# A change to a kernel

A Trainium2 kernel in Tile. Each change is traced through the code before it is run; then its result is given, and at the end why.

## The inputs

From the reference program:

~~~python
D_MODEL = 1024
BATCH = 1
SEQ = 256
DEPTH = 2
D_MIX = D_MODEL
D_POOL = D_MIX // 2
D_HGRN = D_MIX - D_POOL
POOL_WINDOWS = (2, 4, 8, 16)
N_POOL_GROUPS = len(POOL_WINDOWS)
POOL_GROUP_DIM = D_POOL // N_POOL_GROUPS
HGRN_HEADS = 4
HGRN_HEAD_DIM = D_HGRN // HGRN_HEADS
CHUNK = 64
D_IN = D_POOL + 4 * D_HGRN
D_FF = ((8 * D_MODEL // 3 + 127) // 128) * 128
ALPHA = (2.0 * DEPTH) ** 0.25
BETA = (8.0 * DEPTH) ** -0.25
LN_EPS = 1e-5
RMS_EPS = 1e-6
kernel_name = "macaron_pool_hgrn2_deepnorm_hybrid"
_drawn_inputs = setup_inputs
def setup_inputs(seed: int = 0) -> dict:
    key = jax.random.key(seed)
    ks = jax.random.split(key, 16)
    nrm = jax.random.normal
    f32 = jnp.float32
    x = nrm(ks[0], (BATCH, SEQ, D_MODEL), f32)
    w_in = nrm(ks[1], (DEPTH, D_MODEL, D_IN), f32) * D_MODEL ** -0.5
    pool_w = nrm(ks[2], (DEPTH, N_POOL_GROUPS, POOL_GROUP_DIM, POOL_GROUP_DIM), f32) * POOL_GROUP_DIM ** -0.5
    pool_scale = 1.0 + 0.02 * nrm(ks[3], (DEPTH, D_POOL), f32)
    lb_param = 0.5 * nrm(ks[4], (DEPTH, D_HGRN), f32)
    hgrn_norm_g = 1.0 + 0.02 * nrm(ks[5], (DEPTH, HGRN_HEAD_DIM), f32)
    w_out = nrm(ks[6], (DEPTH, D_MIX, D_MODEL), f32) * (D_MIX ** -0.5 * BETA)
    ffn1_gate = nrm(ks[7], (DEPTH, D_MODEL, D_FF), f32) * D_MODEL ** -0.5
    ffn1_up = nrm(ks[8], (DEPTH, D_MODEL, D_FF), f32) * D_MODEL ** -0.5
    ffn1_down = nrm(ks[9], (DEPTH, D_FF, D_MODEL), f32) * (D_FF ** -0.5 * BETA)
    ffn2_gate = nrm(ks[10], (DEPTH, D_MODEL, D_FF), f32) * D_MODEL ** -0.5
    ffn2_up = nrm(ks[11], (DEPTH, D_MODEL, D_FF), f32) * D_MODEL ** -0.5
    ffn2_down = nrm(ks[12], (DEPTH, D_FF, D_MODEL), f32) * (D_FF ** -0.5 * BETA)
    ln_g = 1.0 + 0.02 * nrm(ks[13], (DEPTH, 3, D_MODEL), f32)
    ln_b = 0.02 * nrm(ks[14], (DEPTH, 3, D_MODEL), f32)
    return {"x": x, "w_in": w_in, "pool_w": pool_w, "pool_scale": pool_scale, "lb_param": lb_param,
            "hgrn_norm_g": hgrn_norm_g, "w_out": w_out, "ffn1_gate": ffn1_gate, "ffn1_up": ffn1_up,
            "ffn1_down": ffn1_down, "ffn2_gate": ffn2_gate, "ffn2_up": ffn2_up, "ffn2_down": ffn2_down,
            "ln_g": ln_g, "ln_b": ln_b}
def setup_inputs(seed=0):
    import zlib
    import numpy as np
    out = dict(_drawn_inputs(seed))
    spreads = {}
    factors = {'pool_scale': 8.0, 'hgrn_norm_g': 8.0}
    for name, (base, spread) in spreads.items():
        noise = np.random.default_rng([zlib.crc32(name.encode()), seed]).standard_normal(out[name].shape)
        drawn = base * np.exp(spread * noise) if base else spread * noise
        out[name] = __import__('jax').numpy.asarray(drawn.astype(out[name].dtype))
    for name, factor in factors.items():
        out[name] = (out[name] * factor).astype(out[name].dtype)
    return out
~~~

## The kernel

This version passes the check below.

~~~python
from contextlib import ExitStack
import numpy as np
import concourse.bass as bass
import concourse.tile as tile
from concourse import mybir
from concourse.masks import make_identity
from concourse._compat import with_exitstack
F32 = mybir.dt.float32
F32R = mybir.dt.float32r
U8 = mybir.dt.uint8
AF = mybir.ActivationFunctionType
ALU = mybir.AluOpType
PSUM = bass.MemoryType.PSUM
P = 128
D = 1024
S = 256
DEPTH = 2
KT = D // P
DFF = 2816
GW = 256
NG = DFF // GW
NB = 5
NH = 4
ET = 1024
ALPHA = (2.0 * DEPTH) ** 0.25
LN_EPS = 1e-5
RMS_EPS = 1e-6
LEVELS = (128, 64, 32, 16, 8, 4, 2)
WINDOWS = (2, 4, 8, 16)
WOUT_ORDER = (4, 5, 6, 7, 0, 1, 2, 3)
TINY = 2.0 ** -60
NEG = -1e30
RAW, NW, NX, ND = 5, 8, 2, 5
AHEAD = 400
class Later:
    def __init__(self):
        self.clock, self.count, self.queue = 0, 0, []
    def __call__(self, slots, fn):
        self.queue.append((self.clock + slots, self.count, fn))
        self.count += 1
    def run(self, until):
        while self.queue:
            item = min(self.queue, key=lambda q: q[:2])
            if item[0] > until:
                return
            self.queue.remove(item)
            item[2]()
    def tick(self):
        self.clock += 1
        self.run(self.clock)
    def wait(self, ready):
        while not ready():
            item = min(self.queue, key=lambda q: q[:2])
            self.queue.remove(item)
            item[2]()
@with_exitstack
def trunk(ctx: ExitStack, tc: tile.TileContext, t, out: bass.AP):
    nc = tc.nc
    pool = lambda name, bufs, **kw: ctx.enter_context(tc.tile_pool(name=name, bufs=bufs, **kw))
    cp = pool("const", 1)
    rawp = pool("raw", RAW)
    wp = pool("w", NW)
    xp = pool("x", 3)
    xtp = pool("xt", 3)
    sp = pool("small", 2)
    gbp = pool("gb", 1)
    psa = pool("psa", 4, space=PSUM)
    psg = pool("psg", 2, space=PSUM)
    pst = pool("pst", 2, space=PSUM)
    ctx.enter_context(tc.manual_schedule(engines={mybir.EngineType.PE}))
    later = Later()
    def scoped(name):
        p = tc.tile_pool(name=name, bufs=1, side="right", reuse_waits="tile")
        return p, p.__enter__()
    def mm3(ps, lh, ll, wh, wl, start, stop):
        nc.tensor.matmul(ps, lh, wh, start=start, stop=False)
        nc.tensor.matmul(ps, lh, wl, start=False, stop=False)
        nc.tensor.matmul(ps, ll, wh, start=False, stop=stop)
        later.tick()
    def halves(dst_h, dst_l, src):
        nc.scalar.copy(dst_h, src)
        nc.vector.tensor_tensor(dst_l, src, dst_h.bitcast(F32), ALU.subtract)
    def weight(src, p=None, name="w", bufs=NW, cuts=1):
        p = p or wp
        raw = rawp.tile([P, ET], F32, name="raw")
        wh = p.tile([P, ET], F32R, name=name + "h", bufs=bufs)
        wl = p.tile([P, ET], F32R, name=name + "l", bufs=bufs)
        for c in range(cuts):
            cs = slice(c * ET // cuts, (c + 1) * ET // cuts)
            nc.sync.dma_start(raw[:, cs], src[:, cs])
            halves(wh[:, cs], wl[:, cs], raw[:, cs])
        return wh, wl
    x, xT = [None, None], [None, None]
    class Transposed:
        def __init__(self, nat, slots):
            self.h = xtp.tile([P, KT, P], F32R, name="xth")
            self.l = xtp.tile([P, KT, P], F32R, name="xtl")
            self.nat, self.done = nat, 0
            for n in slots:
                later(n, self.part)
        def part(self):
            c = self.done
            pt = pst.tile([P, 4, P], F32, name="pt")
            for k in range(4):
                nc.tensor.transpose(pt[:, k, :], self.nat[:, (4 * c + k) * P:(4 * c + k + 1) * P], ident)
            halves(self.h[:, 4 * c:4 * c + 4, :], self.l[:, 4 * c:4 * c + 4, :], pt)
            self.done = c + 1
    def project(hf, ps, ws):
        xt = xT[hf]
        for kt in range(KT):
            later.wait(lambda: xt.done > kt // 4)
            wh, wl = ws[kt // 2]
            cs = slice((kt % 2) * 512, (kt % 2) * 512 + 512)
            mm3(ps, xt.h[:, kt, :], xt.l[:, kt, :], wh[:, cs], wl[:, cs], kt == 0, kt == KT - 1)
    def load_x(hf):
        x[hf] = xp.tile([P, D], F32, name="x")
        for c in range(2):
            cs = slice(c * 512, c * 512 + 512)
            nc.sync.dma_start(x[hf][:, cs], t["x"][hf * P:(hf + 1) * P, cs])
    load_x(0)
    ident = cp.tile([P, P], F32, name="ident")
    make_identity(nc, ident)
    neghalf = cp.tile([P, NH], F32, name="neghalf")
    nc.gpsimd.memset(neghalf, -0.5)
    cumM = cp.tile([P, 9, P], F32R, name="cumM")
    masks = cp.tile([P, 896], U8, name="masks")
    dmask = cp.tile([P, 512], U8, name="dmask")
    bands = cp.tile([P, 3, 4, P], F32, name="bands")
    pscale = cp.tile([P, DEPTH, 4], F32, name="pscale")
    la = cp.tile([P, 512], F32, name="la")
    lm = cp.tile([P, 512], F32, name="lm")
    def load_consts():
        for j in range(2):
            n = 4 + j
            cm = rawp.tile([P, n, P], F32, name="raw", padded_shape=[P, 5, P])
            nc.sync.dma_start(cm, t["cumM"][:, 4 * j:4 * j + n, :])
            nc.scalar.copy(cumM[:, 4 * j:4 * j + n, :], cm)
        for dst, src, n in ((masks, t["masks"], 896), (dmask, t["dmask"], 512)):
            st = rawp.tile([P, n], F32, name="raw")
            nc.sync.dma_start(st, src)
            nc.vector.tensor_copy(dst, st)
        nc.sync.dma_start(bands, t["bands"])
        nc.sync.dma_start(pscale, t["pscale"])
    def load_gb(l, i):
        g = gbp.tile([P, D], F32, name="lng")
        b = gbp.tile([P, D], F32, name="lnb")
        nc.sync.dma_start(g, t["ln_g"][l, i:i + 1, :].to_broadcast([P, D]))
        nc.sync.dma_start(b, t["ln_b"][l, i:i + 1, :].to_broadcast([P, D]))
        return g, b
    def layer_norm(hf, accs, scale, gb, last=False):
        z = xp.tile([P, D], F32, name="x")
        st = sp.tile([P, 2, 6], F32, name="st")
        mv = sp.tile([P, 2], F32, name="mv")
        rs = sp.tile([P, 1], F32, name="rs")
        for c in range(2):
            cs = slice(c * 512, c * 512 + 512)
            nc.vector.scalar_tensor_tensor(z[:, cs], accs[c], scale, x[hf][:, cs], ALU.mult, ALU.add)
            nc.vector.bn_stats(st[:, c, :], z[:, cs])
        nc.vector.bn_aggr(mv, st.rearrange("p a b -> p (a b)"))
        nc.vector.tensor_scalar_add(rs, mv[:, 1:2], LN_EPS / ALPHA ** 2)
        nc.gpsimd.tensor_tensor(rs, rs, neghalf[:, 0:1], ALU.pow)
        for c in range(2):
            cs = slice(c * 512, c * 512 + 512)
            nc.vector.scalar_tensor_tensor(z[:, cs], z[:, cs], mv[:, 0:1], gb[0][:, cs], ALU.subtract, ALU.mult)
            nc.vector.scalar_tensor_tensor(z[:, cs], z[:, cs], rs, gb[1][:, cs], ALU.mult, ALU.add)
            if last:
                nc.sync.dma_start(out[hf * P:(hf + 1) * P, cs], z[:, cs])
        x[hf] = z
        if not last:
            xT[hf] = Transposed(z, (13, 14))
    class FFN:
        def __init__(self, l, w, ln_i, last, held=None):
            self.gu_src, self.dn_src, self.last = t["gu"][l, w], t["dn"][l, w], last
            self.held = held or scoped("ffn")
            self.p = self.held[1]
            self.accs = [None, None]
            self.gw, self.dw, self.ht = {}, {}, {}
            self.ln = (l, ln_i)
            self.gb = None
            self.n = 0
        def weights(self, g, cuts=1):
            ws = []
            for kq in range(4):
                extra = self.n % (NW + NX) >= NW
                ws.append(weight(self.gu_src[g, kq], *((self.p, "wx", NX) if extra else (wp, "w", NW)), cuts))
                self.n += 1
            self.gw[g] = ws
        def G(self, g, hf):
            if g not in self.gw:
                self.weights(g)
            ps = psg.tile([P, 2 * GW], F32, name="gu")
            project(hf, ps, self.gw[g])
            if g not in self.dw:
                self.dw[g] = [weight(self.dn_src[2 * g + i], self.p, "d", ND) for i in range(2)]
            sil = self.p.tile([P, GW], F32, name="sil", bufs=2)
            hn = self.p.tile([P, GW], F32, name="hn", bufs=2)
            with tc.high_priority(offset=AHEAD):
                nc.scalar.activation(sil, ps[:, 0:GW], AF.Silu)
                nc.vector.tensor_tensor(hn, sil, ps[:, GW:2 * GW], ALU.mult)
            later(2 if g == NG - 1 and hf == 1 else 6, lambda: self.T(g, hf, hn))
        def T(self, g, hf, hn):
            pt = pst.tile([P, 2, P], F32, name="pt")
            for i in range(2):
                nc.tensor.transpose(pt[:, i, :], hn[:, i * P:(i + 1) * P], ident)
            hth = self.p.tile([P, 2, P], F32R, name="hth", bufs=2)
            htl = self.p.tile([P, 2, P], F32R, name="htl", bufs=2)
            with tc.high_priority(offset=AHEAD):
                halves(hth, htl, pt)
            self.ht[g, hf] = (hth, htl)
        def D(self, g, hf):
            later.wait(lambda: (g, hf) in self.ht)
            hth, htl = self.ht[g, hf]
            if g == 0:
                self.accs[hf] = [psa.tile([P, 512], F32, name="acc") for _ in range(2)]
            if self.gb is None:
                self.gb = load_gb(*self.ln)
            dw = self.dw[g]
            for c in range(2):
                cs = slice(c * 512, c * 512 + 512)
                for i in range(2):
                    mm3(self.accs[hf][c], hth[:, i, :], htl[:, i, :], dw[i][0][:, cs], dw[i][1][:, cs],
                        g == 0 and i == 0, g == NG - 1 and i == 1)
            if g == NG - 1:
                layer_norm(hf, self.accs[hf], 0.5 / ALPHA, self.gb, self.last)
        def run(self):
            G, D = self.G, self.D
            G(0, 0)
            G(1, 0)
            D(0, 0)
            G(0, 1)
            D(1, 0)
            for s in range(2, NG):
                G(s, 0)
                D(s - 2, 1)
                G(s - 1, 1)
                D(s, 0)
            G(NG - 1, 1)
            D(NG - 2, 1)
            D(NG - 1, 1)
    def lower_bounds():
        pr = rawp.tile([P, 2, 512], F32, name="raw")
        for i in range(2):
            nc.sync.dma_start(pr[:, i, :], t["lb"][i:i + 1, :].to_broadcast([P, 512]))
        p0, p1 = pr[:, 0, :], pr[:, 1, :]
        m, r = la, lm
        nc.vector.tensor_tensor(m, p0, p1, ALU.max)
        for p in (p0, p1):
            nc.vector.tensor_tensor(p, p, m, ALU.subtract)
            nc.scalar.activation(p, p, AF.Exp)
        nc.vector.tensor_tensor(m, p0, p1, ALU.add)
        nc.vector.reciprocal(r, m)
        for p in (p0, p1):
            nc.vector.tensor_tensor(p, p, r, ALU.mult)
        nc.vector.tensor_tensor(p1, p0, p1, ALU.add)
        nc.vector.tensor_tensor(p1, p1, p0, ALU.subtract)
        nc.vector.tensor_scalar(p0, p1, -1.0, 1.0, ALU.mult, ALU.add)
        for dst, v in ((m, p1), (r, p0)):
            nc.vector.tensor_scalar_max(dst, v, TINY)
            nc.scalar.activation(dst, dst, AF.Ln)
            nc.vector.tensor_scalar(v, v, 0.0, NEG, ALU.is_le, ALU.mult)
            nc.vector.tensor_tensor(dst, dst, v, ALU.add)
    def log_sigmoid(dst, src, tmp):
        nc.scalar.activation(tmp, src, AF.Abs)
        nc.scalar.activation(tmp, tmp, AF.Exp, scale=-1.0)
        nc.scalar.activation(tmp, tmp, AF.Ln, bias=1.0)
        nc.vector.scalar_tensor_tensor(dst, src, 0.0, tmp, ALU.min, ALU.subtract)
    def mixer(l, before):
        win = t["win"][l]
        W = {}
        def block(b, hf):
            if b not in W:
                W[b] = [weight(win[b, kq]) for kq in range(4)]
            ps = psg.tile([P, 512], F32, name="gu")
            project(hf, ps, W[b])
            return ps
        before.held[0].__exit__(None, None, None)
        guard, mp = scoped("mix")
        ps_f0 = block(0, 0)
        tc.keep_in_program_order(nc.scalar.preload_act_table_set("natural_log_exp_and_others"))
        if l == 0:
            load_consts()
        pw = mp.tile([P, 4, P], F32, name="pw")
        nc.sync.dma_start(pw, t["pw"][l])
        gn = mp.tile([P, P], F32, name="gn")
        nc.sync.dma_start(gn, t["gn"][l:l + 1, :].to_broadcast([P, P]))
        lf, kn, qn, v, sg, u, mt = ([None, None] for _ in range(7))
        kT, qT, A256, Pm, P01 = [None, None], [None, None], [None, None], [None, None], [None]
        def mixed(hf):
            mt[hf] = (xtp.tile([P, KT, P], F32R, name="xth"), xtp.tile([P, KT, P], F32R, name="xtl"))
            return mt[hf]
        def post_f(hf, ps):
            f = mp.tile([P, 512], F32, name="tA", bufs=2)
            nc.scalar.copy(f, ps)
            tmp = mp.tile([P, 512], F32, name="tB", bufs=2)
            ls = mp.tile([P, 512], F32, name="tC", bufs=2)
            log_sigmoid(ls, f, tmp)
            if l > 0:
                nc.vector.tensor_tensor(ls, ls, lm, ALU.add)
            kn[hf] = mp.tile([P, 512], F32, name="kn")
            nc.vector.tensor_tensor(f, ls, f, ALU.subtract)
            nc.scalar.activation(kn[hf], f, AF.Exp)
            if l > 0:
                nc.vector.tensor_tensor(tmp, ls, la, ALU.subtract)
                nc.vector.tensor_tensor(ls, ls, la, ALU.max)
                nc.scalar.activation(tmp, tmp, AF.Abs)
                nc.scalar.activation(tmp, tmp, AF.Exp, scale=-1.0)
                nc.scalar.activation(tmp, tmp, AF.Ln, bias=1.0)
                nc.vector.tensor_tensor(ls, ls, tmp, ALU.add)
            lh = mp.tile([P, 512], F32R, name="lh", bufs=2)
            ll = mp.tile([P, 512], F32R, name="ll", bufs=2)
            halves(lh, ll, ls)
            lf[hf] = (lh, ll)
            def go():
                kT[hf] = flip(kn[hf], "kT")
            later(13, go)
        def flip(nat, name):
            pt = pst.tile([P, NH, P], F32, name="pt")
            for h in range(NH):
                nc.tensor.transpose(pt[:, h, :], nat[:, h * P:(h + 1) * P], ident)
            o = mp.tile([P, NH, P], F32, name=name)
            nc.vector.tensor_copy(o, pt)
            return o
        def post_q(hf, ps):
            A256[hf] = mp.tile([P, NH, P], F32, name=f"A{hf}")
            q = mp.tile([P, 512], F32, name="tA", bufs=2)
            nc.scalar.activation(q, ps, AF.Copy, scale=float(P) ** -0.5)
            def go():
                qT[hf] = flip(q, "qT")
                later(4, lambda: diagonal(hf))
                for h in range(NH):
                    later(2 + 2 * h, lambda h=h: decays(hf, h))
                later(10, lambda: grams(hf, 0))
                later(15, lambda: grams(hf, 1))
                if hf == 1:
                    later(20, cross)
            later(3, go)
        def diagonal(hf):
            Pm[hf] = mp.tile([P, NH, P], F32, name="Pm", bufs=2)
            nc.gpsimd.memset(Pm[hf], 0.0)
            pd = psa.tile([P, NH, P], F32, name="acc")
            for h in range(NH):
                nc.tensor.matmul(pd[:, h, :], kT[hf][:, h, :], qT[hf][:, h, :], start=True, stop=True)
            nc.vector.copy_predicated(Pm[hf], dmask.rearrange("p (h t) -> p h t", h=NH), pd)
        Es = [[None, None], [None, None]]
        def order(hf):
            return ([0, 1, 2, 3, 5, 6, 7], 4) if hf == 0 else ([0, 1, 2, 3, 4, 5, 6], 7)
        def decays(hf, h):
            lh, ll = lf[hf]
            hp, j = h // 2, h % 2
            if j == 0:
                Es[hf][hp] = mp.tile([P, 2, 8, P], F32, name="E", bufs=2)
            E = Es[hf][hp]
            hs = slice(h * P, (h + 1) * P)
            for c in range(2):
                pe = psa.tile([P, 4, P], F32, name="acc")
                m0 = 4 * c + c * hf
                nc.tensor.matmul(pe, lh[:, hs], cumM[:, m0:m0 + 4, :], start=True, stop=False)
                nc.tensor.matmul(pe, ll[:, hs], cumM[:, m0:m0 + 4, :], start=False, stop=True)
                nc.scalar.activation(E[:, j, 4 * c:4 * c + 4, :], pe, AF.Exp)
            if j == 0:
                return
            pairs = slice(2 * hp, 2 * hp + 2)
            idx, x256 = order(hf)
            for i in range(7):
                B = LEVELS[i]
                half = B // 2
                view = lambda a: a.rearrange("p j (n b) -> p j n b", b=B)
                e = view(E[:, :, idx[i], :])
                for src, sl in ((kT, slice(0, half)), (qT, slice(half, B))):
                    s_ = view(src[hf][:, pairs, :])
                    nc.vector.tensor_tensor(e[:, :, :, sl], e[:, :, :, sl], s_[:, :, :, sl], ALU.mult)
            nc.vector.tensor_tensor(A256[hf][:, pairs, :], E[:, :, x256, :],
                                    (kT if hf == 0 else qT)[hf][:, pairs, :], ALU.mult)
        def grams(hf, hp):
            E = Es[hf][hp]
            pairs = slice(2 * hp, 2 * hp + 2)
            idx, x256 = order(hf)
            for n in range(0, 7, 4):
                ps = psa.tile([P, 4, 2, 64], F32, name="acc")
                levels = range(n, min(n + 4, 7))
                view = lambda a, B: a.rearrange("p j (n b) -> p j n b", b=B)
                for i in levels:
                    B = LEVELS[i]
                    e = view(E[:, :, idx[i], :], B)
                    for j in range(2):
                        nc.tensor.matmul(ps[:, i - n, j, :], E[:, j, idx[i], :], e[:, j, :, B // 2:B],
                                         start=True, stop=True)
                for i in levels:
                    B = LEVELS[i]
                    nc.vector.copy_predicated(
                        view(Pm[hf][:, pairs, :], B)[:, :, :, B // 2:B],
                        masks[:, i * P:(i + 1) * P].rearrange("p (j n b) -> p j n b", j=2, b=B // 2),
                        ps[:, i - n].rearrange("p j (n b) -> p j n b", b=B // 2))
        def cross():
            px = psa.tile([P, NH, P], F32, name="acc")
            for h in range(NH):
                nc.tensor.matmul(px[:, h, :], A256[0][:, h, :], A256[1][:, h, :], start=True, stop=True)
            P01[0] = mp.tile([P, NH, P], F32, name="P01")
            nc.scalar.copy(P01[0], px)
        def post_v(hf, ps):
            v[hf] = mp.tile([P, 512], F32, name="v", bufs=2)
            nc.scalar.copy(v[hf], ps)
        def post_g(hf, ps):
            g = mp.tile([P, 512], F32, name="tA", bufs=2)
            nc.scalar.copy(g, ps)
            tmp = mp.tile([P, 512], F32, name="tB", bufs=2)
            s_ = mp.tile([P, 512], F32, name="sg", bufs=2)
            log_sigmoid(s_, g, tmp)
            nc.scalar.activation(s_, s_, AF.Exp)
            nc.vector.tensor_tensor(s_, s_, g, ALU.mult)
            for h in range(NH):
                nc.gpsimd.tensor_tensor(s_[:, h * P:(h + 1) * P], s_[:, h * P:(h + 1) * P], gn, ALU.mult)
            sg[hf] = s_
            later(7, lambda: output(hf))
        def output(hf):
            po = psa.tile([P, NH, P], F32, name="acc")
            for h in range(NH):
                hs = slice(h * P, (h + 1) * P)
                nc.tensor.matmul(po[:, h, :], Pm[hf][:, h, :], v[hf][:, hs], start=True, stop=hf == 0)
                if hf == 1:
                    nc.tensor.matmul(po[:, h, :], P01[0][:, h, :], v[0][:, hs], start=False, stop=True)
            sq = mp.tile([P, NH, P], F32, name="tB", bufs=2)
            nc.scalar.activation(sq, po, AF.Square)
            ms = sp.tile([P, NH], F32, name="ms")
            nc.vector.tensor_reduce(ms, sq, mybir.AxisListType.X, ALU.add)
            nc.vector.tensor_scalar(ms, ms, 1.0 / P, RMS_EPS, ALU.mult, ALU.add)
            nc.gpsimd.tensor_tensor(ms, ms, neghalf, ALU.pow)
            y = mp.tile([P, NH, P], F32, name="y", bufs=2)
            for h in range(NH):
                nc.vector.scalar_tensor_tensor(y[:, h, :], po[:, h, :], ms[:, h:h + 1],
                                               sg[hf][:, h * P:(h + 1) * P], ALU.mult, ALU.mult)
            def go():
                mixed(hf)
                pt = pst.tile([P, NH, P], F32, name="pt")
                for h in range(NH):
                    nc.tensor.transpose(pt[:, h, :], y[:, h, :], ident)
                halves(mt[hf][0][:, 4:8, :], mt[hf][1][:, 4:8, :], pt)
                ready[hf] += 1
            later(9, go)
        ready = [0, 0]
        def post_u(hf, ps):
            u[hf] = mp.tile([P, 512], F32, name="u", bufs=2)
            nc.scalar.copy(u[hf], ps)
            def pooled():
                pp = pst.tile([P, 4, P], F32, name="pt")
                for g in range(4):
                    gs = slice(g * P, (g + 1) * P)
                    if hf == 0:
                        nc.tensor.matmul(pp[:, g, :], u[0][:, gs], bands[:, 0, g, :], start=True, stop=True)
                    else:
                        nc.tensor.matmul(pp[:, g, :], u[1][:, gs], bands[:, 1, g, :], start=True, stop=False)
                        nc.tensor.matmul(pp[:, g, :], u[0][:, gs], bands[:, 2, g, :], start=False, stop=True)
                pl = mp.tile([P, 4, P], F32, name="pl")
                nc.scalar.copy(pl, pp)
                later(4, lambda: mapped(pl))
            def mapped(pl):
                py = pst.tile([P, 4, P], F32, name="pt")
                for g in range(4):
                    nc.tensor.matmul(py[:, g, :], pw[:, g, :], pl[:, g, :], start=True, stop=True)
                yt = mp.tile([P, 4, P], F32, name="yt")
                for g in range(4):
                    nc.vector.tensor_scalar_mul(yt[:, g, :], py[:, g, :], pscale[:, l, g:g + 1])
                halves(mt[hf][0][:, 0:4, :], mt[hf][1][:, 0:4, :], yt)
                ready[hf] += 1
            later(3, pooled)
        post_f(0, ps_f0)
        post_q(0, block(1, 0))
        post_f(1, block(0, 1))
        post_q(1, block(1, 1))
        for b, post in ((2, post_v), (3, post_g), (4, post_u)):
            for hf in range(2):
                post(hf, block(b, hf))
        if l == 0:
            lower_bounds()
        gb = load_gb(l, 1)
        ws = {kt: weight(t["wout"][l, kt]) for kt in WOUT_ORDER}
        for hf in range(2):
            accs = [psa.tile([P, 512], F32, name="acc") for _ in range(2)]
            for n, kt in enumerate(WOUT_ORDER):
                later.wait(lambda: ready[hf] > n // 4)
                for c in range(2):
                    cs = slice(c * 512, c * 512 + 512)
                    mm3(accs[c], mt[hf][0][:, kt, :], mt[hf][1][:, kt, :], ws[kt][0][:, cs], ws[kt][1][:, cs],
                        n == 0, n == KT - 1)
            layer_norm(hf, accs, 1.0 / ALPHA, gb)
        guard.__exit__(None, None, None)
    xT[0] = Transposed(x[0], (0, 0))
    later.run(0)
    f = FFN(0, 0, 0, False)
    f.weights(0, 2)
    load_x(1)
    xT[1] = Transposed(x[1], (4, 6))
    f.run()
    for l in range(DEPTH):
        mixer(l, f)
        last = l == DEPTH - 1
        f = FFN(l, 1, 2, last)
        f.run()
        if not last:
            f = FFN(l + 1, 0, 0, False, f.held)
            f.run()
    f.held[0].__exit__(None, None, None)
def _constants():
    i = np.arange(P)
    s, tt = i[:, None], i[None, :]
    cum = np.zeros((P, 9, P), np.float32)
    masks = np.zeros((P, 7, 2, 64), np.float32)
    mats = []
    for n, B in enumerate(LEVELS):
        mid = (tt // B) * B + B // 2
        second = tt >= mid
        mats.append(np.where(second, (s >= mid) & (s <= tt), (s > tt) & (s < mid)))
        ok = (s // B == tt // B) & (s % B < B // 2) & (tt % B >= B // 2)
        cols = i[(i % B) >= B // 2]
        masks[:, n, :, :] = ok[:, None, cols]
    after, upto = s > tt, s <= tt
    for n, m in enumerate(mats[:4] + [after] + mats[4:] + [upto]):
        cum[:, n] = m
    dmask = np.broadcast_to(np.eye(P, dtype=np.float32)[:, None, :], (P, 4, P)).reshape(P, 512)
    bands = np.zeros((P, 3, 4, P), np.float32)
    for g, w in enumerate(WINDOWS):
        near = (s <= tt) & (tt - s < w)
        eye = (s == tt).astype(np.float32)
        bands[:, 0, g] = near / np.minimum(tt + 1, w).astype(np.float32) - eye
        bands[:, 1, g] = near / np.float32(w) - eye
        bands[:, 2, g] = (tt + P - s < w) / np.float32(w)
    return cum, masks.reshape(P, 896), dmask, bands
def _layout(inputs):
    a = {k: np.asarray(v) for k, v in inputs.items()}
    def gu(gate, up):
        both = np.stack([gate, up], axis=2).reshape(DEPTH, KT // 2, 2, P, 2, NG, GW)
        return both.transpose(0, 5, 1, 3, 2, 4, 6).reshape(DEPTH, NG, KT // 2, P, ET)
    w_in = a["w_in"].reshape(DEPTH, KT // 2, 2, P, NB, 512)[:, :, :, :, [2, 1, 3, 4, 0]]
    cum, masks, dmask, bands = _constants()
    return {
        "x": a["x"].reshape(S, D),
        "gu": np.stack([gu(a["ffn1_gate"], a["ffn1_up"]), gu(a["ffn2_gate"], a["ffn2_up"])], axis=1),
        "dn": np.stack([a["ffn1_down"], a["ffn2_down"]], axis=1).reshape(DEPTH, 2, DFF // P, P, D),
        "win": w_in.transpose(0, 4, 1, 3, 2, 5).reshape(DEPTH, NB, KT // 2, P, ET),
        "wout": a["w_out"].reshape(DEPTH, KT, P, D),
        "pw": a["pool_w"].transpose(0, 2, 1, 3),
        "pscale": a["pool_scale"].reshape(DEPTH, 4, P).transpose(2, 0, 1),
        "lb": a["lb_param"],
        "gn": a["hgrn_norm_g"],
        "ln_g": a["ln_g"],
        "ln_b": a["ln_b"],
        "cumM": cum,
        "masks": masks,
        "dmask": dmask,
        "bands": bands,
    }
def kernel(**inputs):
    import concourse.bacc as bacc
    from concourse.bass_utils import run_bass_kernel_spmd
    nc = bacc.Bacc("TRN2", target_bir_lowering=False, num_devices=1, dynamic_dma_scratch_size=1024)
    arrays, aps = {}, {}
    for name, v in _layout(inputs).items():
        v = np.ascontiguousarray(v)
        arrays[f"in_{name}"] = v
        aps[name] = nc.dram_tensor(f"in_{name}", v.shape, mybir.dt.from_np(v.dtype), kind="ExternalInput").ap()
    out = nc.dram_tensor("out_0", (S, D), F32, kind="ExternalOutput").ap()
    with tile.TileContext(nc) as tc:
        trunk(tc, aps, out)
    r = run_bass_kernel_spmd(nc, [arrays], core_ids=[0])
    return np.asarray(r.results[0]["out_0"]).reshape(1, S, D)
~~~

## The check

Each version is built for the chip and then run in the instruction-level simulator with its race detector on. The run must end, and the outputs must be finite and agree with the reference within bounds. A version can fail by a data race, a semaphore race, a deadlock, NaN or inf, wrong values, a read of memory that it has not written, or a refusal by the build. The simulator fills memory that was never written with NaN and refuses most reads of bytes that still belong to an earlier tile. Tile gives a tile its slot at its first write; tiles of one tag take their slots in the order in which the code first writes them, while other ready work may be reordered; a deadlock over slots is found when the kernel is built.

## Change 1, to the kernel above

~~~diff
--- before.py
+++ after.py
@@ -117,6 +117,7 @@
         for c in range(2):
             cs = slice(c * 512, c * 512 + 512)
             nc.sync.dma_start(x[hf][:, cs], t["x"][hf * P:(hf + 1) * P, cs])
+    nc.scalar.preload_act_table_set("silu_and_others")
     load_x(0)
     ident = cp.tile([P, P], F32, name="ident")
     make_identity(nc, ident)
@@ -167,10 +168,11 @@
                 nc.sync.dma_start(out[hf * P:(hf + 1) * P, cs], z[:, cs])
         x[hf] = z
         if not last:
-            xT[hf] = Transposed(z, (13, 14))
+            xT[hf] = Transposed(z, (15, 17) if hf else (13, 15))
     class FFN:
-        def __init__(self, l, w, ln_i, last, held=None):
+        def __init__(self, l, w, ln_i, first=False, last=False, held=None):
             self.gu_src, self.dn_src, self.last = t["gu"][l, w], t["dn"][l, w], last
+            self.first = first
             self.held = held or scoped("ffn")
             self.p = self.held[1]
             self.accs = [None, None]
@@ -197,13 +199,13 @@
             with tc.high_priority(offset=AHEAD):
                 nc.scalar.activation(sil, ps[:, 0:GW], AF.Silu)
                 nc.vector.tensor_tensor(hn, sil, ps[:, GW:2 * GW], ALU.mult)
-            later(2 if g == NG - 1 and hf == 1 else 6, lambda: self.T(g, hf, hn))
+            later(6, lambda: self.T(g, hf, hn))
         def T(self, g, hf, hn):
             pt = pst.tile([P, 2, P], F32, name="pt")
             for i in range(2):
                 nc.tensor.transpose(pt[:, i, :], hn[:, i * P:(i + 1) * P], ident)
-            hth = self.p.tile([P, 2, P], F32R, name="hth", bufs=2)
-            htl = self.p.tile([P, 2, P], F32R, name="htl", bufs=2)
+            hth = self.p.tile([P, 2, P], F32R, name="hth", bufs=3)
+            htl = self.p.tile([P, 2, P], F32R, name="htl", bufs=3)
             with tc.high_priority(offset=AHEAD):
                 halves(hth, htl, pt)
             self.ht[g, hf] = (hth, htl)
@@ -225,18 +227,33 @@
         def run(self):
             G, D = self.G, self.D
             G(0, 0)
-            G(1, 0)
-            D(0, 0)
-            G(0, 1)
-            D(1, 0)
-            for s in range(2, NG):
+            if self.first:
+                G(0, 1)
+                D(0, 0)
+                G(1, 0)
+                D(0, 1)
+                G(2, 0)
+                D(1, 0)
+            else:
+                G(1, 0)
+                D(0, 0)
+                G(0, 1)
+                D(1, 0)
+                G(2, 0)
+                D(0, 1)
+            G(1, 1)
+            D(2, 0)
+            for s in range(3, NG - 1):
                 G(s, 0)
                 D(s - 2, 1)
                 G(s - 1, 1)
                 D(s, 0)
+            G(NG - 1, 0)
+            G(NG - 2, 1)
+            D(NG - 1, 0)
             G(NG - 1, 1)
-            D(NG - 2, 1)
-            D(NG - 1, 1)
+            for g in range(NG - 3, NG):
+                D(g, 1)
     def lower_bounds():
         pr = rawp.tile([P, 2, 512], F32, name="raw")
         for i in range(2):
@@ -326,14 +343,15 @@
             nc.scalar.activation(q, ps, AF.Copy, scale=float(P) ** -0.5)
             def go():
                 qT[hf] = flip(q, "qT")
-                later(4, lambda: diagonal(hf))
+                later(5, lambda: diagonal(hf))
+                lag = 3 + 6 * l
                 for h in range(NH):
-                    later(2 + 2 * h, lambda h=h: decays(hf, h))
-                later(10, lambda: grams(hf, 0))
-                later(15, lambda: grams(hf, 1))
+                    later(lag + 2 * h, lambda h=h: decays(hf, h))
+                later(lag + 8, lambda: grams(hf, 0))
+                later(lag + 13, lambda: grams(hf, 1))
                 if hf == 1:
-                    later(20, cross)
-            later(3, go)
+                    later(lag + 17, cross)
+            later(4, go)
         def diagonal(hf):
             Pm[hf] = mp.tile([P, NH, P], F32, name="Pm", bufs=2)
             nc.gpsimd.memset(Pm[hf], 0.0)
@@ -452,7 +470,7 @@
                         nc.tensor.matmul(pp[:, g, :], u[0][:, gs], bands[:, 2, g, :], start=False, stop=True)
                 pl = mp.tile([P, 4, P], F32, name="pl")
                 nc.scalar.copy(pl, pp)
-                later(4, lambda: mapped(pl))
+                later(5, lambda: mapped(pl))
             def mapped(pl):
                 py = pst.tile([P, 4, P], F32, name="pt")
                 for g in range(4):
@@ -462,7 +480,7 @@
                     nc.vector.tensor_scalar_mul(yt[:, g, :], py[:, g, :], pscale[:, l, g:g + 1])
                 halves(mt[hf][0][:, 0:4, :], mt[hf][1][:, 0:4, :], yt)
                 ready[hf] += 1
-            later(3, pooled)
+            later(5, pooled)
         post_f(0, ps_f0)
         post_q(0, block(1, 0))
         post_f(1, block(0, 1))
@@ -484,20 +502,21 @@
                         n == 0, n == KT - 1)
             layer_norm(hf, accs, 1.0 / ALPHA, gb)
         guard.__exit__(None, None, None)
-    xT[0] = Transposed(x[0], (0, 0))
-    later.run(0)
-    f = FFN(0, 0, 0, False)
-    f.weights(0, 2)
+    f = FFN(0, 0, 0, first=True)
+    with tc.manual_schedule(engines={mybir.EngineType.Activation, mybir.EngineType.DVE}):
+        xT[0] = Transposed(x[0], (0, 0))
+        later.run(0)
+        f.weights(0, 2)
     load_x(1)
-    xT[1] = Transposed(x[1], (4, 6))
+    xT[1] = Transposed(x[1], (5, 7))
     f.run()
     for l in range(DEPTH):
         mixer(l, f)
         last = l == DEPTH - 1
-        f = FFN(l, 1, 2, last)
+        f = FFN(l, 1, 2, last=last)
         f.run()
         if not last:
-            f = FFN(l + 1, 0, 0, False, f.held)
+            f = FFN(l + 1, 0, 0, held=f.held)
             f.run()
     f.held[0].__exit__(None, None, None)
 def _constants():
~~~

### Trace

1. The diff in order.
- `preload_act_table_set("silu_and_others")` is added before `load_x(0)`; it touches no tile.
- The layer-norm `Transposed` slots go from (13, 14) to (13, 15) or (15, 17); tags `xth`, `xtl`, `pt`.
- `FFN.__init__` gets `first`, with `last` and `held` as keywords.
- The delay of `T` is always 6; `hth` and `htl` go from 2 to 3 buffers.
- `FFN.run` has a new order of `G` and `D`; among others it touches tags `dh`, `dl`, `wh`, `wl`, `wxh`, `wxl`, `hth`, `htl`, `gu`, `acc`.
- Mixer delays change: `go` 4, `diagonal` 5, `decays` from `lag = 3 + 6 * l`, `grams`, `cross`, `mapped` 5, `pooled` 5.
- At the start, `FFN` is built before `xT[0]`, and the first transposes and weights are under a manual schedule for Activation and DVE; `xT[1]` uses (5, 7).

2. Preload. It names a table set and has no operand tile. A later Silu that needs another set gets its load by the back end, according to the Trainium skill's ScalarE page. It moves no bytes of any tile, so it cannot alter an output.

3. Keyword change. The calls are `FFN(0, 0, 0, first=True)`, `FFN(l, 1, 2, last=last)` and `FFN(l + 1, 0, 0, held=f.held)`. Against `(l, w, ln_i, first, last, held)` each binds correctly. `self.first` is set before `run` reads it.

4. Space. Two extra tiles of 2 x 128 x 4 = 1024 bytes add 2 KiB to the FFN scope. Rough total: constants about 16.5 KiB, raw 20, w 64, x 12, xt 24, gb 8, FFN scope 16 + 40 + 2 + 2 + 6 = 66. That is about 211 KiB of 224, with a DMA scratch that the kernel sets to 1024. It is more than 5 KiB clear.

5. The startup. Under the manual schedule Activation and DVE take program order: halves of two `pt` tiles, then four weights of two cuts each. Each weight takes one `raw` slot (4 of 5) and one `wh`/`wl` pair (4 of 8). Nothing there depends on a later instruction: `ident` is written by `make_identity` earlier and `x[0]` by `load_x(0)`. This closes.

6. The new FFN order, first trips. `G(g, ...)` allocates `dw[g]` at its first call: `weight(self.dn_src[2 * g + i], self.p, "d", ND) for i in range(2)`. So each g takes two `dh` and two `dl` tiles, out of `ND` = 5 slots per tag. A tile's slot is released after its last access, which is `D(g, 1)` here, since both halves of the sequence read the same `dw[g]`.
Non-first path: G(0,0), G(1,0), D(0,0), G(0,1), D(1,0), G(2,0), D(0,1), G(1,1), D(2,0). At G(2,0), dw[0] and dw[1] hold 4 slots; `dw[2][0]` takes the fifth and `dw[2][1]` waits for `dw[0][0]`. The next reader of `dw[2]` is D(2,0), after D(0,1). The wait is met.
First path: D(0,1) stands before G(2,0), so it is looser still.

7. Middle trip, s = 6. Order: G(6,0), D(4,1), G(5,1), D(6,0). At G(6,0) dw[4] and dw[5] hold 4 slots, `dw[6][0]` takes the fifth, and `dw[6][1]` waits for `dw[4][0]`. D(4,1) is written ahead of D(6,0), so PE reads `dw[4]` for the last time before it needs `dw[6]`. This is the margin of the passing order, and it holds through the loop's last trip, s = 9 (`range(3, NG - 1)` with NG = 11): G(9,0), D(7,1), G(8,1), D(9,0).

8. Tail: G(10,0), G(9,1), D(10,0), G(10,1), then D(8,1), D(9,1), D(10,1). Question: does `dw[10]` get both slots before D(10,0)? After D(7,1), dw[7] is released. dw[8] still has D(8,1) ahead, and dw[9] still has D(9,1): 4 of 5 slots. `dw[10][0]` takes the fifth. `dw[10][1]` is the sixth live tile of `dh` (and of `dl`), and needs the slot of `dw[8][0]`.
The last reader of `dw[8][0]` is in D(8,1), which is now written after D(10,0) and G(10,1).
D(10,0) reads `dw[i]` for i = 0 and 1; its second `mm3` reads `dw[10][1]`. In the old tail D(8,1) came after `G(10, 0)` but before `D(10, 0)`, so it freed the slot in time.

9. Could the scheduler break the circle by running D(8,1) earlier? `tc.manual_schedule(engines={mybir.EngineType.PE})` covers the whole trunk, so the matmuls stay in written order: D(8,1) follows D(10,0) on PE. Could `dw[10][1]` get some other slot? The `d` tags belong to `self.p` alone with bufs=5, and the tag is shared by no other free tile. So the cast into `dw[10][1]` waits for D(8,1), D(8,1) waits on PE behind D(10,0), and D(10,0) waits for `dw[10][1]`. It is a closed cycle on every schedule, with no timing in it.

10. Other tags in the tail. `hth`: the `T` order is (9,0), (8,1), (10,0), (9,1), (10,1). With 3 slots, (9,1) reuses (9,0), whose D(9,0) precedes it. (10,1) comes due 6 ticks after G(10,1), and D(8,1) takes 4 ticks, so it falls in D(9,1), after D(8,1). `gu` weights: gw[9] and gw[10] take 8 of 10 slots. Both are sound.

11. Mixer delays. `decays` now starts at lag 3 or 9 and `grams` at lag + 8, two ticks after the last `decays` at lag + 6, except that `grams(hf, 0)` needs only the pair-0 `E` of lag + 2. `later.wait` covers `ready`. `cross` at lag + 17 for hf 1 precedes `output(1)`, which comes many blocks later. Nothing here is met before step 8's cycle, since the first FFN runs first.

12. Weighing. The slot cycle of steps 8 and 9 already occurs in FFN(0, 0, 0): six live tiles for five slots, with the releaser behind the waiter on an in-order PE. It is certain and found at the build. The forecast is a deadlock over the `d` tags in the tail of `FFN.run`.

Verdict before the run: it deadlocks (chance of passing: 3 in 100).

### Result

The version deadlocked.

~~~text
DeadlockException: Deadlock detected!
Tile lng_2500 (needed by I-2502, InstDMACopy from kernel.py::148) is waiting for a slot of tag 'lng' (without tag= or offset=, a tile's tag is its name) of pool 'gb' (bufs=1); all of that tag's slots are held by lng_261.
Tile lnb_2501 (needed by I-2503, InstDMACopy from kernel.py::149) is waiting for a slot of tag 'lnb' (without tag= or offset=, a tile's tag is its name) of pool 'gb' (bufs=1); all of that tag's slots are held by lnb_262.
Tile dh_1482 (needed by I-1485, InstTensorCopy from kernel.py::81) is waiting for a slot of tag 'dh' (without tag= or offset=, a tile's tag is its name) of pool 'ffn' (bufs=5); all of that tag's slots are held by dh_1212, dh_1218, dh_1344, dh_1350, dh_1476.
Tile wh_1754 (needed by I-1757, InstTensorCopy from kernel.py::81) is waiting for a slot of tag 'wh' (without tag= or offset=, a tile's tag is its name) of pool 'w' (bufs=8); all of that tag's slots are held by wh_1420, wh_1426, wh_1432, wh_1438, wh_1671, wh_1677, wh_1683, wh_1689.
Tile raw_1996 (needed by I-1999, InstDMACopy from kernel.py::90) is waiting for a slot of tag 'raw' (without tag= or offset=, a tile's tag is its name) of pool 'raw' (bufs=5); all of that tag's slots are held by raw_1481, raw_1753, raw_1759, raw_1765, raw_1771.
If the tiles on a line above must be live at the same time, raise bufs= for their tag or give some of them another tag.
  line 581, in kernel: with tile.TileContext(nc) as tc:
~~~

## Trying a fix

Steps 8 and 9 found it: `dh_1212` and `dh_1218` are `dw[8]`, `dh_1344` and `dh_1350` `dw[9]`, `dh_1476` and the waiting `dh_1482` `dw[10]`. A sixth slot, `ND` = 6, keeps the new tail; moving `D(8,1)` forward would undo it.

~~~diff
--- before.py
+++ after.py
@@ -31,5 +31,5 @@
 TINY = 2.0 ** -60
 NEG = -1e30
-RAW, NW, NX, ND = 5, 8, 2, 5
+RAW, NW, NX, ND = 5, 8, 2, 6
 AHEAD = 400
 class Later:
~~~

Six slots hold `dw[8]`, `dw[9]` and `dw[10]`, and `dw[7]` is free after `D(7,1)`, so the cycle is gone. The FFN scope grows by 8 KiB to 74 KiB, just under the mixer scope's 74.5 KiB, which already fits there. The mixer's new delays were never reached; recounted, every `E`, `kT` and `qT` slot is released before its reuse, for both lags. A miscount there or a race at the startup is the remaining risk. Chance of passing: 88 in 100.

The patched version passed the check.

The run confirms that six slots remove the cycle and that the scopes fit; on a chip the patched version was not run. It cures the fault and makes the FFN scope 8 KiB larger. "never reached" holds for the ordering only: `lng_2500` shows that the mixer was traced.

## Why change 1 failed

The rule is that a tile keeps its slot until its last access, and that no call may read on PE a tile that waits for a slot whose releasing call stands behind it on PE, which `manual_schedule` holds in written order. It comes from the code, and the message confirms the tag.

In the passing kernel the loop ran to s = 10 with `D(s - 2, 1)` before `D(s, 0)`, so `D(8, 1)` freed the slots in time.

On a chip. The build stops while the instructions are being ordered, so no program exists and nothing reaches a chip.

The trace in hindsight. The forecast was right. Steps 8 and 9 decided it, and the message agrees with the count.

Step 11 is false in "which comes many blocks later". Counted from `post_q(1)`, `cross` falls due at tick 24 or 30, and `output(1)` at 4 blocks of 8 ticks plus 7, so 39. The gap is 15 or 9 ticks, under two blocks. The order claimed still holds.

The patched version's pass shows that the other retimed parts build and run in the simulator.

To carry over. When a change reorders calls that share a fixed-slot tag on an engine held in written order, count the live tiles of that tag at each new position, above all in the tail, where a release may have moved behind the call that needs its slot.
